# A change to a kernel

A Trainium2 kernel in raw Bass. Each change is traced through the code before it is run; then its result is given, and at the end why.

## The inputs

From the reference program:

~~~python
D_MODEL = 1024
BATCH = 1
SEQ = 256
DEPTH = 1
GRID_W = 64
ATT_HEADS = 8
ATT_KV_HEADS = 2
ATT_HEAD_DIM = 64
ATT_WIDTH = ATT_HEADS * ATT_HEAD_DIM
ATT_KV_WIDTH = ATT_KV_HEADS * ATT_HEAD_DIM
ROPE_AXIS_DIM = ATT_HEAD_DIM // 2
ROPE_THETA = 10000.0
Q_BLOCK = 128
HG_HEADS = 4
HG_F_DIM = 128
HG_I_DIM = 128
HG_F_WIDTH = HG_HEADS * HG_F_DIM
HG_WIDTH = HG_HEADS * HG_I_DIM
HG_CHUNK = 64
MIN_FORGET = 1e-6
N_BRANCHES = 2
N_EXPERTS = 16
EC_CAPACITY_FACTOR = 2
EXPERT_FF = 2048
NORM_EPS = 1e-6
IN_SPLITS = (ATT_WIDTH, ATT_KV_WIDTH, ATT_KV_WIDTH,
             HG_F_WIDTH, HG_F_WIDTH, HG_F_WIDTH,
             HG_WIDTH, HG_WIDTH,
             N_BRANCHES * D_MODEL)
IN_WIDTH = sum(IN_SPLITS)
DEPTH_2 = 2
CHUNK = 64
N_A_LAYERS = DEPTH_2 // 2
N_B_LAYERS = DEPTH_2 - N_A_LAYERS
GMLP_BLOCK = 128
GMLP_WIDTH = D_MODEL
GMLP_GROUPS = 8
GMLP_GROUP_DIM = GMLP_WIDTH // GMLP_GROUPS
ATTN_HEADS = 16
HEAD_DIM = D_MODEL // ATTN_HEADS
LEFT_CHUNKS = 8
REL_CLIP = 256
def setup_inputs(seed=0):
    out = dict(first_inputs(seed))
    for name, value in second_inputs(seed + 1).items():
        if name != "x":
            out[name + "_2"] = value
    return out
def setup_inputs(seed=0):
    import zlib
    import numpy as np
    out = dict(_drawn_inputs(seed))
    spreads = {}
    factors = {'ada_b': 3.686,
     'norm_mix_w': 8.0,
     'norm_ffn_w': 7.706,
     'q_norm_w': 8.0,
     'k_norm_w': 8.0,
     'hg_norm_w': 8.0,
     'a_ln_b_2': 133.734,
     'norm_g_2': 2.909,
     'a_ln_g_2': 27.558,
     'a_b_s_2': 24.627,
     'kv_norm_g_2': 6.173,
     'b_rel_bias_2': 2.816}
    for name, (base, spread) in spreads.items():
        noise = np.random.default_rng([zlib.crc32(name.encode()), seed]).standard_normal(out[name].shape)
        drawn = base * np.exp(spread * noise) if base else spread * noise
        out[name] = __import__('jax').numpy.asarray(drawn.astype(out[name].dtype))
    for name, factor in factors.items():
        out[name] = (out[name] * factor).astype(out[name].dtype)
    return out
~~~

## The kernel

This version passes the check below. Parts that the changes do not touch are left out, as marked.

~~~python
from contextlib import ExitStack
import concourse.bass as bass
from concourse import mybir
F32 = mybir.dt.float32
F32R = mybir.dt.float32r
BF16 = mybir.dt.bfloat16
U32 = mybir.dt.uint32
I16 = mybir.dt.int16
ALU = mybir.AluOpType
ACT = mybir.ActivationFunctionType
AX = mybir.AxisListType.X
P = 128
S = 256
T = S // P
D = 1024
KD = D // P
NB = 512
SLOT = KD * NB
# ... lines 19 to 23 left out
HG, HGD = 4, 128
LEVELS = 9
NE, CAP, FF = 16, 32, 2048
PER_EXPERT = 12
FFH = 4096
FJ = FFH // NB
BHEADS, BHD = 16, 64
EPS, LN_EPS, MIN_F = 1e-6, 1e-5, 1e-6
NEG = -1e30
# ... lines 33 to 44 stand in the diff
    + [("og", 2, 0), ("W8", 2, 1), ("PT00", 2, 2), ("PT01", 2, 3), ("pv00", 1, 2), ("pv01", 1, 3), ("adc7", 1, 0), ("ada8", 1, 0)]
    + [("W9", 2, 1)]
    + [("PT10", 2, 2), ("PT11", 2, 3), ("adc8", 1, 0), ("pv10", 1, 2), ("pv11", 1, 3), ("ada9", 1, 0), ("ohgT", 2, 2)]
    + [("ada4", 1, 3), ("adc9", 1, 0), ("W10", 2, 3), ("adr4", 1, 2), ("ada5", 1, 0)]
    + [("ya0", 2, 1), ("adr5", 1, 2), ("ya1", 2, 0), ("yh0", 2, 2), ("yh1", 2, 3)]
    + [("mTa", 2, 0), ("mTb", 2, 1), ("ada10", 1, 2), ("mo0", 2, 2), ("adr10", 1, 0), ("mo1", 2, 3), ("ada11", 1, 2)]
# ... lines 51 to 54 left out
    + [("bs2", 2, 0), ("bT0", 2, 3), ("bs3", 2, 0), ("bq1", 2, 1), ("bT2", 2, 2), ("bo0", 1, 3), ("bT3", 2, 0), ("bs1", 2, 1)]
    + [("bo23", 1, 2), ("bs4", 2, 0), ("bmt0", 2, 3), ("bs5", 2, 1), ("bT1", 2, 2), ("bT4", 2, 0), ("bo1", 1, 2), ("bo45", 1, 0)]
    + [("bT5", 2, 1), ("bmt1", 2, 1), ("nT5t0", 2, 2), ("nT5t1", 2, 0), ("up10", 2, 0), ("up11", 2, 2)]
)
JOB_AT = {job[0]: i for i, job in enumerate(JOBS)}
PAIR = [job[2] if len(job) > 2 else i % 4 for i, job in enumerate(JOBS)]
# ... lines 61 to 67 stand in the diff
)
A_SLABS = [("v0", "v0"), ("v1", "v1"), ("u0", "u0"), ("u1", "u1"), ("am0", "am0"), ("am1", "am1")]
B_SLABS = [(j, j) for j in ("bv0", "bv1", "bk0", "bq0", "bk1", "bq1", "bm0", "bm1")]
N_FIRST = len(FIRST_SLABS)
N_EXPERT = NE * PER_EXPERT
AT_EXPERT = N_FIRST
# ... lines 74 to 79 left out
def cut_of(name):
    if name in ("W0", "W1", "W2", "bk0", "bk1", "bq0", "bq1"):
        return "n", (None, name)
    if name in ("att", "hg"):
        job = {"att": "ya", "hg": "yh"}[name]
# ... lines 85 to 153 left out
def build(nc, A, out):
    with ExitStack() as ctx:
        def sb(name, shape, dt=F32):
            return ctx.enter_context(nc.sbuf_tensor(name, shape, dt))
        def sem(name):
            return ctx.enter_context(nc.semaphore(name))
        PS = ctx.enter_context(nc.psum_tensor("PS", [P, 8, NB], F32))
# ... lines 161 to 169 left out
        hT = [sb(f"hT{i}", [P, KD, S], F32R) for i in range(2)]
        consts = sb("consts", [P, C_END])
        vcol = sb("vcol", [P, P])
        modc = sb("modc", [P, 48])
        aff1 = sb("aff1", [P, KD])
        aff2 = sb("aff2", [P, KD])
        crep = sb("crep", [P, KD, 32])
        csil = sb("csil", [P, KD])
# ... lines 178 to 182 left out
        vrow = tmp[:, 0:P]
# ... lines 184 to 187 left out
        small = sb("small", [P, 256])
# ... lines 189 to 200 left out
        part = at(32, 2 * NB).rearrange("p (b n) -> p b n", b=2)
# ... lines 202 to 267 left out
        bias = at(48, 4096).rearrange("p (h m) -> p h m", h=BHEADS)
        psum_full = [sem(f"psum_full{i}") for i in range(4)]
        psum_drained = [sem(f"psum_drained{i}") for i in range(4)]
        slab_in = [sem(f"slab_in{i}") for i in range(R + 4)]
        chunk_high, chunk_low = sem("chunk_high"), sem("chunk_low")
        half_done, chunk_used = sem("half_done"), sem("chunk_used")
        high_out = sem("high_out")
        slot_passed = sem("slot_passed")
        slab_done = sem("slab_done")
        ident_in, tables_in, x_in, rows_in, wr_in = (
            sem(n) for n in ("ident_in", "tables_in", "x_in", "rows_in", "wr_in"))
        vrow_in, vrow_in2 = sem("vrow_in"), sem("vrow_in2")
        bias1_in, ln_in, ws_in, bias_in, out_written = (
            sem(n) for n in ("bias1_in", "ln_in", "ws_in", "bias_in", "out_written"))
        grow_in = [sem(f"grow_in{i}") for i in range(2)]
        filled = sem("filled")
        norm_ssq, norm_var, norm_std, norm_rstd = (sem(n) for n in ("norm_ssq", "norm_var", "norm_std", "norm_rstd"))
# ... lines 285 to 292 stand in the diff
        qk_var, qk_std, qk_rstd = (sem(n) for n in ("qk_var", "qk_std", "qk_rstd"))
        qk_ready = [sem(f"qk_ready{t}") for t in range(T)]
        row_max, row_exp, prob_ready = (sem(n) for n in ("row_max", "row_exp", "prob_ready"))
        hgate_ready, o_ssq, o_var, o_std, ohg_ready = (
            sem(n) for n in ("hgate_ready", "o_ssq", "o_var", "o_std", "ohg_ready"))
        merged_ready, yh_tile = sem("merged_ready"), sem("yh_tile")
        r_max, r_exp, r_ready, top_ready = (sem(n) for n in ("r_max", "r_exp", "r_ready", "top_ready"))
        xe_ready, silu_ready, hid_ready, hid_turned, hidT_ready, ye_ready, comb_done = (
            sem(n) for n in ("xe_ready", "silu_ready", "hid_ready", "hid_turned", "hidT_ready", "ye_ready", "comb_done"))
        ln_var, ln_std, ln_ready = (sem(n) for n in ("ln_var", "ln_std", "ln_ready"))
        post_ssq, post_var, post_std = (sem(n) for n in ("post_ssq", "post_var", "post_std"))
        relu_ready, sqr_ready, sqr_high, hidden_ready = (
            sem(n) for n in ("relu_ready", "sqr_ready", "sqr_high", "hidden_ready"))
        shifted, low_out = sem("shifted"), sem("low_out")
        kv_low, q_high = sem("kv_low"), sem("q_high")
        oatt_high, oatt_low, bd_in, wsT_ready = (
            sem(n) for n in ("oatt_high", "oatt_low", "bd_in", "wsT_ready"))
        rows_picked, rows_scaled, rows_out = (sem(n) for n in ("rows_picked", "rows_scaled", "rows_out"))
        dve_step, pool_step = sem("dve_step"), sem("pool_step")
        grow_free, bias_masked = sem("grow_free"), sem("bias_masked")
        sums_inverted, sum_rows_out, out_high, out_low = (
            sem(n) for n in ("sums_inverted", "sum_rows_out", "out_high", "out_low"))
        X_MIX, X_EXP, X_GM, X_F0, X_AT = (4 * i for i in range(1, 6))
        def pair(job):
            return PAIR[JOB_AT[job]]
# ... lines 318 to 320 left out
        def bank(job, b):
            return PS[:, 2 * pair(job) + b, :]
        def wait_full(eng, job):
            eng.wait_ge(psum_full[pair(job)], NTH[JOB_AT[job]])
        def wait_drained(eng, job):
            eng.wait_ge(psum_drained[pair(job)], DRAINED[JOB_AT[job]])
        def wait_slab(eng, n):
            eng.wait_ge(slab_in[slot_of(n)], ARRIVED[n])
        def slot(n):
            i = slot_of(n)
            if i == R + 3:
                return hX[:, :]
            if i >= R:
                return at(48 if i == R + 2 else 16 * (i - R), SLOT)
            return ring_a[:, i, :] if i < RS else ring_b[:, i - RS, :]
# ... lines 336 to 365 left out
        def high_count(job, b):
            return 2 * SPLIT_JOBS.index(job) + b + 1
# ... lines 368 to 372 left out
        def hankel(table):
            v = table[0, :, 129:129 + S]
            return bass.AP(tensor=v.tensor, offset=v.offset, ap=[[1, P], [table.shape[2], BHEADS], [1, S]])
        def turned_round(t):
            return slice(S - 1 - t * P, S - 1 - (t + 1) * P if t == 0 else None, -1)
        def paired(k):
# ... lines 379 to 385 stand in the diff
                   (V_BS, A["a_b_s_2"][0]), (V_LB, A["hg_lower_bounds"][0].rearrange("a (h p) -> (a h) p", p=P))]
        def softmax_of(n):
            units = 8 if n < 2 else 4
            i = 8 * B_POS[n]
            pr = bp[B_POS[n] % 4].rearrange("p (u w) -> p u w", u=units)
            return units, pr, soft[:, i:i + units], soft[:, 48 + i:48 + i + units]
        def out_and_sums(job):
            v = banks(job)
            return (v[:, :, 0:S], v[:, :, S:NB]) if len(job) == 4 else (v[:, 0, :], v[:, 1, :])
# ... lines 395 to 399 left out
        def first_rows(half, b):
            return (at(40, 1024) if half else tmp)[:, b * NB:(b + 1) * NB]
        def rotate(eng, link, t, scratch):
# ... lines 403 to 416 left out
            eng.tensor_tensor(x2, r[2], r[3], ALU.add).then_inc(qk_ready[t], 1)
        block = ctx.enter_context(nc.Block())
        @block.sync
        def _(sp):
            def slab_free(n):
                before = BEFORE[n]
                if n == AT_EXPERT:
                    wait_full(sp, "ya1")
                elif n == AT_EXPERT + 1:
                    wait_full(sp, "yh1")
                    sp.wait_ge(merged_ready, 4)
                elif n == AT_EXPERT + 2:
                    wait_full(sp, "rt")
                elif AT_EXPERT + RS <= n < AT_EXPERT + R:
                    wait_used(sp, C_A - 1)
                elif before is None:
                    return
                elif before in LAST_CHUNK:
                    sp.wait_ge(chunk_low, LAST_CHUNK[before] + 1)
                elif before < AT_EXPERT:
                    wait_full(sp, FIRST_SLABS[before][1])
                else:
                    sp.wait_ge(slab_done, done_count(before))
            def load(n, src, k=KD, dst=None):
                slab_free(n)
# ... lines 442 to 456 stand in the diff
                    load(n, columns(A["w_in"][0], W_COLS[name]))
                elif name in ("att", "hg"):
                    load(n, A[f"w_branch_{name}"][0].rearrange("(k p) n -> p k n", p=P), 4)
                else:
                    load(n, columns(A["w_out"][0], int(name[3:]) * NB))
            def expert_slab(e, i):
                if i < 8:
                    w = A["w_exp_gate"] if i < 4 else A["w_exp_up"]
                    return w[0, e, (i % 4) * 256:(i % 4 + 1) * 256, :].rearrange("(p k) n -> p (k n)", k=2)
                return A["w_exp_down"][0, e, (i - 8) * NB:(i - 7) * NB, :].rearrange("(p q) n -> p (q n)", q=4)
            def load_expert(e, i):
                n = AT_EXPERT + e * PER_EXPERT + i
                load(n, expert_slab(e, i), dst=slot(n))
# ... lines 470 to 473 left out
            with sp.Fori(1, NE - 1) as e:
                for i in range(PER_EXPERT):
                    ahead = R + i
                    sp.wait_ge(slab_done, e * PER_EXPERT + (i + 1))
                    sp.sem_inc(slot_passed, 1)
                    at_slot = AT_EXPERT + PER_EXPERT + ahead % PER_EXPERT
                    src = expert_slab(e + ahead // PER_EXPERT, ahead % PER_EXPERT)
                    sp.dma_start(slot(at_slot), src).then_inc(slab_in[slot_of(at_slot)], 16)
# ... lines 482 to 496 left out
            for name, _ in B_SLABS:
                w = {"bk": A["w_k_2"], "bv": A["w_v_2"], "bq": A["b_w_q_2"][0], "bm": A["b_w_o_2"][0]}[name[:2]]
                load(SLAB_AT[name], columns(w, int(name[-1]) * NB))
            mlp_slabs(1)
            for t in range(T):
                for half in range(2):
                    cols = slice(half * NB, (half + 1) * NB)
                    sp.wait_ge(x_ready, X_AT + 2 * t + half + 1)
                    sp.dma_start(out[0, t * P:(t + 1) * P, cols], x[:, t, cols]).then_inc(out_written, 16)
            sp.wait_ge(out_written, 64)
        @block.gpsimd
        def _(pool):
            steps = [0]
            def link(ins):
# ... lines 511 to 527 stand in the diff
            pool.dma_start(wqk[:, 0:64], A["q_norm_w"][0].partition_broadcast(P)).then_inc(rows_in, 16)
            pool.dma_start(wqk[:, 64:128], A["k_norm_w"][0].partition_broadcast(P)).then_inc(rows_in, 16)
            pool.dma_start(hgw[:, :], A["hg_norm_w"][0].partition_broadcast(P)).then_inc(rows_in, 16)
            pool.wait_ge(lb_ready, 1)
            for d, (f, k) in enumerate(((PF, gkf), (PB, gkb))):
                wait_drained(pool, f"W{d + 1}")
                for h in range(HG):
                    c = d * HG + h
                    pool.tensor_scalar(f[:, h, :], f[:, h, :], small[:, 8 + c:9 + c], small[:, c:c + 1],
                                       ALU.mult, ALU.add).then_inc(forget_ready, 1)
                for h in range(HG):
                    c = d * HG + h
                    pool.tensor_scalar(k[:, h, :], k[:, h, :], small[:, 8 + c:9 + c], small[:, 236:237],
                                       ALU.mult, ALU.add).then_inc(k_ready, 1)
            def sums(lv):
# ... lines 543 to 550 left out
                pool.tensor_tensor(xfl, xfl, pfr[:, :, s - 1:s].broadcast_to(wide), ALU.add).then_inc(sums_ready, 1)
# ... lines 552 to 554 left out
                pool.tensor_tensor(xbr, xbr, pbl[:, :, 0:1].broadcast_to(wide), ALU.add).then_inc(sums_ready, 1)
                pool.wait_ge(exp_ready, taken + 3)
                pool.wait_ge(sums_ready, summed + 1)
                pool.tensor_tensor(pfr, pfr, pfl[:, :, s - 1:s].broadcast_to(wide), ALU.add).then_inc(sums_ready, 1)
                pool.wait_ge(exp_ready, taken + 4)
                pool.wait_ge(sums_ready, summed + 2)
                pool.tensor_tensor(pbl, pbl, pbr[:, :, 0:1].broadcast_to(wide), ALU.add).then_inc(sums_ready, 1)
# ... lines 562 to 569 left out
            pool.dma_start(gate1, A["ada_b"][0, 2 * D:3 * D].partition_broadcast(P)).then_inc(bias1_in, 16)
            pool.dma_start(gate2, A["ada_b"][0, 5 * D:6 * D].partition_broadcast(P)).then_inc(bias1_in, 16)
            pool.wait_ge(x_ready, X_MIX)
            pool.dma_start(blockdiag, A["blockdiag"]).then_inc(bd_in, 16)
            wait_full(pool, "adr11")
            pool.dma_start(lng, A["a_ln_g_2"][0].partition_broadcast(P)).then_inc(ln_in, 16)
            pool.dma_start(ws, A["a_w_s_2"][0].rearrange("g i j -> i g j")).then_inc(ws_in, 16)
# ... lines 577 to 579 left out
            pool.dma_start(lnb, A["a_ln_b_2"][0].partition_broadcast(P)).then_inc(ln_in, 16)
            for n, row in enumerate((A["norm_g_2"][0, 1], A["norm_g_2"][0, 3],
                                     A["norm_g_2"][1, 1], A["norm_g_2"][1, 3])):
# ... lines 583 to 586 left out
                pool.dma_start(grows[n], row.partition_broadcast(P)).then_inc(grow_in[n % 2], 16)
                if n == 1:
                    wait_used(pool, C_BV)
                    pool.dma_start(bias[:, :, :], hankel(A["b_rel_bias_2"])).then_inc(bias_in, 16)
                    pool.wait_ge(bias_in, 16)
                    pool.memset(bias[0:64, :, 0:64], NEG).then_inc(bias_masked, 1)
# ... lines 593 to 599 stand in the diff
            nexts = [0]
            def split_to(last):
                while nexts[0] <= last:
                    c = nexts[0]
                    nexts[0] += 1
                    wait_slab(act, CHUNKS[c][0])
                    if C_A <= c < C_A + NC + 1:
                        act.wait_ge(slab_done, N_EXPERT - NC + BUF[c] + 1 if BUF[c] < NC else 10)
                    elif c == FIRST_ON_BIAS:
                        wait_drained(act, "bs3")
                    elif PREV[c] is not None:
                        wait_used(act, PREV[c])
                    act.activation(part_of(c, 0), raw(c), ACT.Copy).then_inc(chunk_high, 1)
            def x_half(n, t, half):
                return PS[:, 4 + 2 * t + half, :] if n == 2 else x[:, t, half * NB:(half + 1) * NB]
            def squares(n, t, counts=None):
                if n == 2:
                    act.wait_ge(comb_done, t + 1)
                for half in range(2):
                    if counts:
                        act.wait_ge(x_ready, counts[half])
                    i = 4 * n + 2 * t + half
                    if i:
                        act.wait_ge(norm_ssq, i)
                    act.activation(junk[:, NB:D], x_half(n, t, half), ACT.Square,
                                   accum_out=ssq[:, n, t, half:half + 1]).then_inc(norm_ssq, 1)
            def root(n, t):
                act.wait_ge(norm_var, 2 * n + t + 1)
                act.activation(std[:, n, t:t + 1], ssq[:, n, t, 0:1], ACT.Sqrt).then_inc(norm_std, 1)
                act.wait_ge(norm_rstd, 2 * n + t + 1)
                act.activation(xn[:, t, NB:D], x_half(n, t, 1), ACT.Copy, scale=rstd[:, n, t:t + 1])\
                    .then_inc(xn_ready[1], 1)
            def norm(n, t, counts=None):
                squares(n, t, counts)
                root(n, t)
            def by_tile(before, t):
                return [before + 2 * t + 1, before + 2 * t + 2]
            def turn_out(jobs, scale=None, shift=None):
                for half, job in enumerate(jobs):
                    wait_full(act, job)
                    for b in range(2):
                        k0 = 4 * half + 2 * b
                        if scale is None:
                            ins = act.activation(hT[0][:, k0:k0 + 2, :].rearrange("p k s -> p (k s)"), bank(job, b), ACT.Copy)
                        for kk in range(2 if scale is not None else 0):
                            k = k0 + kk
                            ins = act.activation(hT[0][:, k, :], bank(job, b)[:, kk * S:(kk + 1) * S], ACT.Identity,
                                                 scale=scale[:, k:k + 1], bias=shift[:, k:k + 1] if shift is not None else 0.0)
                        ins.then_inc(high_out, 1)
# ... lines 649 to 668 stand in the diff
                                             scale=aff1[:, k:k + 1], bias=modc[:, k:k + 1])
                    ins.then_inc(high_out, 1)
            act.wait_ge(aff_ready, 1)
# ... lines 672 to 677 stand in the diff
                for b in range(2):
                    src = bank(job, b).rearrange("p (h s) -> p h s", h=2)
                    act.activation(k[:, 2 * b:2 * b + 2, :], src, ACT.Sigmoid, scale=-1.0)
                    act.activation(f[:, 2 * b:2 * b + 2, :], src, ACT.Sigmoid).then_inc(psum_drained[pair(job)], 1)
                split_to(CHUNK_OF["W2" if job == "W1" else "W0"] + 3)
# ... lines 683 to 688 left out
            def levels(lv):
# ... lines 690 to 696 left out
                for i, (dst, side, src) in enumerate(pieces):
                    if lv > 1:
                        act.wait_ge(sums_ready, 4 * (lv - 2) + i + 1)
                    act.activation(split(dst[lv % 2], s)[side], split(src, s)[side], ACT.Exp).then_inc(exp_ready, 1)
            def softmax(n, job):
                act.wait_ge(row_max, n + 1)
                src = banks(job).rearrange("p b n -> p (b n)").rearrange("p (u w) -> p u w", u=4)
                for u in range(4):
                    i = 4 * n + u
                    ins = act.activation(prob[n][:, u, :], src[:, u, :], ACT.Exp, scale=0.125,
                                         bias=small[:, 204 + i:205 + i], accum_out=small[:, 220 + i:221 + i])
# ... lines 708 to 717 left out
            wait_full(act, "W0")
            for b in range(2):
                act.activation(gq[:, 2 * b:2 * b + 2, :], bank("W0", b).rearrange("p (h s) -> p h s", h=2), ACT.Silu)\
                    .then_inc(psum_drained[pair("W0")], 1)
# ... lines 722 to 753 left out
            for t in range(T):
                act.activation(hgate[:, t, :], bank("W6", t), ACT.Silu).then_inc(psum_drained[pair("W6")], 1)
# ... lines 756 to 785 left out
            for i in range(2):
                act.activation(ohgR[0][:, 2 * i:2 * i + 2, :].rearrange("p i s -> p (i s)"), bank("ohgT", i),
                               ACT.Copy).then_inc(high_out, 1)
# ... lines 789 to 796 left out
            act.wait_ge(aff_ready, 2)
            for half, job in enumerate(("nT1a", "nT1b")):
                wait_full(act, job)
                for kk in range(2):
                    k = 4 * half + 2 + kk
                    ins = act.activation(hF[:, k, :], bank(job, 1)[:, kk * S:(kk + 1) * S], ACT.Identity,
                                         scale=aff2[:, k:k + 1], bias=modc[:, 24 + k:25 + k])
                ins.then_inc(psum_drained[pair(job)], 1)
            act.wait_ge(r_max, 1)
            for t in range(T):
                ins = act.activation(eprob[:, t, :], bank("rl", 0)[:, t * NE:(t + 1) * NE], ACT.Exp,
                                     bias=small[:, 160 + t:161 + t], accum_out=small[:, 162 + t:163 + t])
            ins.then_inc(r_exp, 1)
            def expert(e, first=False):
                act.wait_ge(slab_done, e * PER_EXPERT + 4)
                act.activation(sg, PS[:, 0, :], ACT.Silu).then_inc(silu_ready, 1)
# ... lines 813 to 817 left out
                act.activation(hidT.rearrange("p i m -> p (i m)"), PS[:, 0, :], ACT.Copy).then_inc(hidT_ready, 1)
# ... lines 819 to 824 left out
            def turn_tile(job, t, scale=None, dst=hT):
                wait_full(act, job)
                cols = slice(t * P, (t + 1) * P)
                for b in range(2):
# ... lines 829 to 831 left out
                    for kk in range(4 if scale is not None else 0):
                        k = 4 * b + kk
                        ins = act.activation(dst[0][:, k, cols], bank(job, b)[:, kk * P:(kk + 1) * P], ACT.Identity,
                                             scale=scale[:, k:k + 1])
                    ins.then_inc(high_out, 1)
# ... lines 837 to 932 left out
            def kv_tile(t):
                job = f"nT4t{t}"
                wait_full(act, job)
                for k in range(KD):
                    ins = act.activation(hR[0][:, k, turned_round(t)], bank(job, k // 4)[:, k % 4 * P:(k % 4 + 1) * P],
                                         ACT.Identity, scale=vcol[:, V_KV + k:V_KV + k + 1])
                    if k % 4 == 3:
                        ins.then_inc(high_out, 1)
# ... lines 941 to 951 left out
            for t in range(T):
                act.wait_ge(kv_low, t + 1)
                for k in range(KD):
                    ins = act.activation(hT[0][:, k, t * P:(t + 1) * P],
                                         bank(f"nT4t{t}", k // 4)[:, k % 4 * P:(k % 4 + 1) * P], ACT.Identity,
                                         scale=vcol[:, V_GB0 + k:V_GB0 + k + 1])
# ... lines 958 to 1018 left out
        def _(dve):
# ... lines 1020 to 1032 left out
            def mean_square(n, t):
# ... lines 1034 to 1036 left out
                dve.tensor_scalar(s0, s0, 1.0 / D, EPS, ALU.mult, ALU.add).then_inc(norm_var, 1)
            def rescale(n, t):
# ... lines 1039 to 1041 left out
                src = PS[:, 4 + 2 * t, :] if n == 2 else x[:, t, 0:NB]
# ... lines 1043 to 1047 left out
            def turn_out(jobs, scale=None, shift=None, dst=hT):
                for half, job in enumerate(jobs):
                    for b in range(2):
                        dve.wait_ge(high_out, high_count(job, b))
                        k0 = 4 * half + 2 * b
                        high = dst[0][:, k0:k0 + 2, :].rearrange("p k s -> p (k s)").bitcast(F32)
                        low = dst[1][:, k0:k0 + 2, :].rearrange("p k s -> p (k s)")
# ... lines 1055 to 1062 left out
                        else:
                            if half:
                                dve.wait_ge(low_out, b + 1)
# ... lines 1066 to 1071 left out
            def copy_out(job, dst, b):
                wait_full(dve, job)
                dve.tensor_copy(dst, bank(job, b)).then_inc(psum_drained[pair(job)], 1)
            def ada_part(s):
                copy_out(f"ada{s}", part2 if 6 <= s < 10 else part[:, s % 2, :], 0)
            def ada_col(s):
                job = f"adc{s}"
                wait_full(dve, job)
                dve.tensor_tensor(modc[:, 4 * s:4 * s + 4], bank(job, 0)[:, 0:4], vcol[:, V_AB + 4 * s:V_AB + 4 * s + 4],
                                  ALU.add).then_inc(psum_drained[pair(job)], 1)
            def ada_row(s, dst):
                job = f"adr{s}"
                wait_full(dve, job)
                dve.tensor_tensor(dst, dst, bank(job, 0), ALU.add).then_inc(psum_drained[pair(job)], 1)
            wait_full(dve, "vecT")
            link(dve.tensor_copy(vcol[:, :], bank("vecT", 0)[:, 0:P]))
            pairs = bank("vecT", 0)[:, P:P + 24].rearrange("p (a r) -> p r a", a=2)
            dve.tensor_copy(vcol[:, V_NF:V_NF + 8].rearrange("p (r a) -> p r a", a=2), pairs[:, 0:4])
            link(dve.tensor_copy(vcol[:, V_AB + 24:V_AB + 40].rearrange("p (r a) -> p r a", a=2), pairs[:, 4:12]))
            dve.tensor_tensor(small[:, 16:24], vcol[:, V_LB:V_LB + 8], vcol[:, V_LB:V_LB + 8], ALU.subtract)\
                .then_inc(lb_in, 1)
            dve.sem_inc(psum_drained[pair("vecT")], 1)
            dve.wait_ge(c_silu, 1)
            for k in range(KD):
                ins = dve.tensor_copy(crep[:, k, :], csil[:, k:k + 1].broadcast_to([P, 32]))
            ins.then_inc(crep_ready, 1)
            for t in range(T):
                mean_square(0, t)
            for t in range(T):
                rescale(0, t)
            dve.wait_ge(lb_exp, 1)
            link(dve.reciprocal(small[:, 32:40], small[:, 24:32]))
# ... lines 1104 to 1135 stand in the diff
                dve.wait_ge(high_out, high_count("nT0b", b))
                dve.wait_ge(shifted, b + 1)
                dve.tensor_tensor(low, first_rows(1, b), high.bitcast(F32), ALU.subtract)\
                    .then_inc(psum_drained[pair("nT0b")], 1)
            split_to(3)
            def factors(lv):
                dve.wait_ge(exp_ready, 4 * lv)
                if lv == 1:
                    wait_drained(dve, "W0")
                dve.tensor_tensor(EQ[lv % 2], EQ[lv % 2], gq, ALU.mult).then_inc(factors_ready, 1)
            def scores(lv):
                job = f"lv{lv}"
                wait_full(dve, job)
                for t in range(T):
                    src = bank(job, t).rearrange("p (h s) -> p h s", h=HG)
                    if lv == 0:
                        dve.tensor_copy(AT[:, t, t], src).then_inc(psum_drained[pair(job)], 1)
                    else:
                        m = masks[:, (lv - 1) * P:lv * P].unsqueeze(1).broadcast_to([P, HG, P])
                        dve.copy_predicated(AT[:, t, t], m, src).then_inc(psum_drained[pair(job)], 1)
# ... lines 1156 to 1161 left out
            dve.tensor_tensor(EK[0], gkf, gkb, ALU.add).then_inc(factors_ready, 1)
            dve.wait_ge(tables_in, 16)
# ... lines 1164 to 1176 left out
            for t in range(T):
# ... lines 1178 to 1180 left out
                dve.tensor_scalar(small[:, 60 + 10 * t:70 + 10 * t], small[:, 60 + 10 * t:70 + 10 * t],
                                  1.0 / AHD, EPS, ALU.mult, ALU.add).then_inc(qk_var, 1)
# ... lines 1183 to 1208 left out
            dve.tensor_copy(akT, bank("kT", 0)[:, 0:S]).then_inc(psum_drained[pair("kT")], 1)
# ... lines 1210 to 1212 left out
            def maxima(n, job):
                wait_full(dve, job)
                m = small[:, 204 + 4 * n:208 + 4 * n]
                src = banks(job).rearrange("p b n -> p (b n)").rearrange("p (u w) -> p u w", u=4)
                link(dve.tensor_reduce(m, src, AX, ALU.max))
                dve.tensor_scalar(m, m, -0.125, None, ALU.mult).then_inc(row_max, 1)
            def normalise(n, job):
# ... lines 1220 to 1222 left out
                dve.tensor_tensor(prob[n], prob[n], rs.unsqueeze(2).broadcast_to([P, 4, S]), ALU.mult).then_inc(prob_ready, 1)
            def half_of_turned(n, job):
                copy_out(job, ptr[n % 2][:, 0:NB], 0)
            def attended(job, t, g):
                wait_full(dve, job)
                dst = oattT.rearrange("p (i s) -> p i s", i=4)[:, 2 * g:2 * g + 2, t * P:(t + 1) * P]
                src = bank(job, 0)[:, 0:S].rearrange("p (i s) -> p i s", i=2)
                dve.tensor_copy(dst, src).then_inc(psum_drained[pair(job)], 1)
# ... lines 1231 to 1240 left out
            dve.tensor_scalar(small[:, 140:148], small[:, 140:148], 1.0 / HGD, EPS, ALU.mult, ALU.add).then_inc(o_var, 1)
# ... lines 1242 to 1267 left out
            dve.tensor_tensor(oattR[1].rearrange("p i s -> p (i s)"), oattT,
                              oattR[0].rearrange("p i s -> p (i s)").bitcast(F32), ALU.subtract).then_inc(oatt_low, 1)
            for i in range(2):
                dve.wait_ge(high_out, high_count("ohgT", i))
                dve.tensor_tensor(ohgR[1][:, 2 * i:2 * i + 2, :].rearrange("p i s -> p (i s)"), bank("ohgT", i),
                                  ohgR[0][:, 2 * i:2 * i + 2, :].rearrange("p i s -> p (i s)").bitcast(F32),
                                  ALU.subtract).then_inc(psum_drained[pair("ohgT")], 1)
# ... lines 1275 to 1599 left out
            def b_scores(n):
# ... lines 1601 to 1607 left out
                for g in range(2):
                    add = bias.rearrange("p (b g) m -> p g b m", g=2)[:, g, b0:b0 + per, 0:width]
                    dve.scalar_tensor_tensor(out=pr[:, g * per:(g + 1) * per, :],
                                             in0=bank(job, g).rearrange("p (u w) -> p u w", u=per), scalar=0.125,
                                             in1=add, op0=ALU.mult, op1=ALU.add).then_inc(psum_drained[pair(job)], 1)
# ... lines 1613 to 1627 left out
            def attended(k, job):
                dve.wait_ge(out_high, k + 1)
                dve.tensor_tensor(out_blocks(job, 1), bout.rearrange("p (b s) -> p b s", b=4), out_blocks(job, 0).bitcast(F32),
                                  ALU.subtract).then_inc(out_low, 1)
# ... lines 1632 to 1672 left out
        def _(pe):
            mm = nc.tensor.matmul
            def begin(job):
                i = JOB_AT[job]
                if NTH[i] > 1:
                    pe.wait_ge(psum_drained[PAIR[i]], DRAINED[i] - JOBS[i][1])
            def end(ins, job):
                ins.then_inc(psum_full[pair(job)], 1)
# ... lines 1681 to 1745 left out
            def turned(job, act, between=lambda: None, second=lambda: None):
                begin(job)
                for half in range(2):
                    c = CHUNK_OF[job] + half
                    pe.wait_ge(chunk_low, c + 1)
                    for b in range(2):
                        for i in range(KD):
                            if (half, b, i) == (0, 0, KD // 2):
                                second()
                            ins = mm3(bank(job, half)[:, b * S:(b + 1) * S],
                                      [part_of(c, j)[:, i, b * P:(b + 1) * P] for j in range(2)],
                                      [a[:, i, :] for a in act], start=i == 0, stop=i == KD - 1)
# ... lines 1758 to 1760 left out
                end(ins, job)
            def ada_part(s):
                job, n = f"ada{s}", SLAB_AT[f"ada{s}"]
                begin(job)
                wait_slab(pe, n)
                for i in range(2):
                    for j in range(4):
# ... lines 1768 to 1773 stand in the diff
                wait_drained(pe, f"ada{s}")
                for i in range(4):
                    ins = mm(bank(job, 0)[:, i:i + 1],
                             part2[:, paired(i)] if s >= 6 else part[:, s % 2, i * P:(i + 1) * P],
                             mean32[:, 0:1],
                             start=True, stop=True)
                end(ins, job)
            def ada_row(s):
                job = f"adr{s}"
                begin(job)
# ... lines 1784 to 1807 stand in the diff
                begin(job)
                if lv == 0:
                    spin_into(4, bank(job, 1)[:, 0:S])
                if lv:
                    pe.wait_ge(exp_ready, 4 * lv - 2)
                pe.wait_ge(factors_ready, lv + 1)
                queries = EQ[lv % 2] if lv else gq
                if lv == 0:
                    wait_drained(pe, "W0")
                for t in range(T):
                    for h in range(HG):
                        qry = t if lv < LEVELS - 1 else 1 - t
                        ins = mm(bank(job, t)[:, h * P:(h + 1) * P], EK[lv % 2][:, h, t * P:(t + 1) * P],
# ... lines 1821 to 1860 left out
            turned("W1", hT, second=lambda: wait_drained(pe, "nT0b"))
# ... lines 1862 to 1946 left out
            pe.wait_ge(tables_in, 16)
# ... lines 1948 to 2080 left out
            def mlp(layer, n, then=None):
                squares, turned = layer * FJ, layer * (FJ - 2)
# ... lines 2083 to 2095 left out
                def up(j, half, c):
                    pe.wait_ge(chunk_low, c + 1)
                    w = [part_of(c, i) for i in range(2)]
                    if half == 0:
                        pe.wait_ge(relu_ready, squares + j - 1)
# ... lines 2101 to 2255 left out
def constants():
    import numpy as np
    c = np.zeros((P, C_END), np.float32)
    i = np.arange(P)
    c[:, C_ID:C_ID + P] = np.eye(P)
    parted = i[:, None] ^ i[None, :]
    masks = np.concatenate([(parted >> lv) == 1 for lv in range(7)], axis=1).astype(np.int16)
    c[:, C_MASK:C_MASK + 7 * P // 2] = masks.view(np.float32)
    c[:, C_IOTA:C_IOTA + S] = np.arange(S)[None, :]
    for t in range(T):
        tok = t * P + i
        c[:, C_TOK + t] = tok
        inv = np.float32(10000.0) ** (-np.arange(0, 32, 2, dtype=np.float32) / np.float32(32))
        pos = np.stack([(tok // 64), (tok % 64)], axis=1).astype(np.float32)
# ... lines 2270 to 2275 stand in the diff
    import numpy as _np
    import concourse.bacc as _bacc
    from concourse.bass_utils import run_bass_kernel_spmd as _run
    nc = _bacc.Bacc("TRN2", target_bir_lowering=False, num_devices=1)
    arrays, aps = {}, {}
    consts, blockdiag = constants()
    own = {"consts": consts, "blockdiag": blockdiag}
# ... lines 2283 to 2286 left out
    out = nc.dram_tensor("out_0_dram", (1, S, D), F32, kind="ExternalOutput").ap()
# ... lines 2288 to 2290 left out
~~~

## The check

Each version is built for the chip and then run in the instruction-level simulator with its race detector on. The run must end, and the outputs must be finite and agree with the reference within bounds. A version can fail by a data race, a semaphore race, a deadlock, NaN or inf, wrong values, a read of memory that it has not written, or a refusal by the build. The simulator fills memory that was never written with NaN and refuses most reads of bytes that still belong to an earlier tile.

## Change 1, to the kernel above

~~~diff
--- before.py
+++ after.py
@@ -33,12 +33,12 @@
 TINY_K = 1e-30
 C_ID, C_MASK, C_IOTA, C_TOK, C_ROPE = 0, 128, 576, 832, 834
 C_SUM = 962
-C_END = 978
+C_SEL = 978
+C_END = 994
 V_C, V_NM, V_NF, V_GA0, V_GA2, V_GB0, V_GB2, V_KV, V_BS, V_LB, V_AB = (8 * i for i in range(11))
 JOBS = (
     [("vecT", 1)]
-    + [(j, 1) for j in ("ada0", "ada1", "adc0", "adc1", "ada2", "adc2")]
-    + [("nT0a", 2), ("nT0b", 2), ("ada3", 1), ("adc3", 1), ("W1", 2, 3), ("W2", 2, 0), ("W0", 2, 1)]
+    + [("mod1", 1, 1), ("nT0a", 2, 3), ("nT0b", 2, 0), ("mcol1", 1, 2), ("W1", 2, 3), ("W2", 2, 0), ("W0", 2, 1)]
     + [("W4", 2, 3), ("lv0", 2, 2), ("lv1", 2, 0), ("lv2", 2, 2), ("W5", 2, 1), ("lv3", 2, 0), ("W3", 2, 3), ("lv4", 2, 2)]
     + [("lv5", 2, 0), ("W6", 2, 1), ("lv6", 2, 2), ("lv7", 2, 0), ("ada6", 1, 1), ("W7", 2, 3), ("lv8", 2, 2)]
     + [("qT", 2, 0), ("kT", 1, 1), ("adc6", 1, 1), ("ada7", 1, 2), ("sc00", 2, 0), ("sc01", 2, 1), ("sc10", 2, 2), ("sc11", 2, 3)]
@@ -61,7 +61,7 @@
 NTH = [PAIR[:i + 1].count(p) for i, p in enumerate(PAIR)]
 DRAINED = [sum(job[1] for j, job in enumerate(JOBS) if PAIR[j] == PAIR[i] and j <= i) for i in range(len(JOBS))]
 FIRST_SLABS = (
-    [(f"ada{i}", f"ada{i}") for i in range(4)]
+    [(f"ada{i}", "mod1") for i in range(4)]
     + [(n, n) for n in ("W1", "W2", "W0", "W4", "W5", "W3", "W6", "W7", "ada6", "W8", "ada7")]
     + [(n, n) for n in ("W9", "ada8", "ada9", "W10", "ada4")] + [("att", "ya1"), ("ada5", "ada5"), ("hg", "yh1")]
     + [("out0", "mo0"), ("ada10", "ada10"), ("ada11", "ada11"), ("out1", "mo1")]
@@ -285,8 +285,8 @@
         xn_ready = [sem(f"xn_ready{h}") for h in range(2)]
         tile_full = sem("tile_full")
         x_ready = sem("x_ready")
-        crep_ready, c_silu, lb_in, lb_exp, lb_ready, aff_ready = (
-            sem(n) for n in ("crep_ready", "c_silu", "lb_in", "lb_exp", "lb_ready", "aff_ready"))
+        c_in, crep_ready, c_silu, lb_in, lb_exp, lb_ready, aff_ready = (
+            sem(n) for n in ("c_in", "crep_ready", "c_silu", "lb_in", "lb_exp", "lb_ready", "aff_ready"))
         forget_ready, log_in, log_ready, k_ready = (sem(n) for n in ("forget_ready", "log_in", "log_ready", "k_ready"))
         exp_ready, sums_ready, factors_ready = (sem(n) for n in ("exp_ready", "sums_ready", "factors_ready"))
         qk_sq = sem("qk_sq")
@@ -379,7 +379,7 @@
             return bass.ds(2 * P * (k // 2) + k % 2, P, step=2)
         def by_rows(v):
             return v.rearrange("(k p) -> k p", p=P)
-        VECTORS = [(V_AB, by_rows(A["ada_b"][0])), (V_C, by_rows(A["c"][0])), (V_NM, by_rows(A["norm_mix_w"][0])),
+        VECTORS = [(V_AB, by_rows(A["ada_b"][0])), (V_NM, by_rows(A["norm_mix_w"][0])),
                    (V_NF, by_rows(A["norm_ffn_w"][0])), (V_GA0, by_rows(A["norm_g_2"][0, 0])),
                    (V_GA2, by_rows(A["norm_g_2"][0, 2])), (V_GB0, by_rows(A["norm_g_2"][1, 0])),
                    (V_GB2, by_rows(A["norm_g_2"][1, 2])), (V_KV, by_rows(A["kv_norm_g_2"])),
@@ -442,15 +442,20 @@
                 sp.dma_start(kn(n, k) if dst is None else dst, src).then_inc(slab_in[slot_of(n)], 16)
             def columns(w, n0, width=NB):
                 return w[:, n0:n0 + width].rearrange("(k p) n -> p k n", p=P)
-            for v, src in VECTORS[:4]:
+            sp.dma_start(small[:, 244:252], A["c"][0].rearrange("(p k) -> p k", k=KD)).then_inc(c_in, 16)
+            for v, src in VECTORS[:3]:
                 sp.dma_start(vrow[v:v + src.shape[0], :], src).then_inc(vrow_in, 16)
             sp.dma_start(vpair[0:4, :], A["norm_ffn_w"][0].rearrange("(r c) -> r c", c=2 * P)).then_inc(vrow_in, 16)
             sp.dma_start(vpair[4:12, :], A["ada_b"][0, 3 * D:5 * D].rearrange("(r c) -> r c", c=2 * P))\
                 .then_inc(vrow_in, 16)
+            ada_rows = A["ada_w"][0].rearrange("(p k) n -> p k n", k=KD)
             for name, _ in FIRST_SLABS:
                 n = SLAB_AT[name]
-                if name.startswith("ada"):
-                    load(n, columns(A["ada_w"][0], int(name[3:]) * NB))
+                if name in ("ada0", "ada1", "ada2", "ada3"):
+                    load(n, ada_rows[:, 2 * n:2 * n + 2, 0:4 * NB], 2)
+                elif name.startswith("ada"):
+                    n0 = int(name[3:]) * NB
+                    load(n, ada_rows[:, :, n0:n0 + NB])
                 elif name == "W5":
                     load(n, columns(A["w_in"][0], W_COLS[name], 256), dst=kn(n)[:, :, 0:256])
                 elif name.startswith("W"):
@@ -511,17 +516,17 @@
                 steps[0] += 1
                 ins.then_inc(pool_step, 1)
                 pool.wait_ge(pool_step, steps[0])
+            pool.memset(vrow[V_C:V_C + 8, :], 0.0).then_inc(filled, 1)
             pool.memset(mean32[:, :], 1.0 / 32).then_inc(filled, 1)
-            for v, src in VECTORS[8:]:
+            for v, src in VECTORS[7:]:
                 pool.dma_start(vrow[v:v + src.shape[0], :], src).then_inc(vrow_in2, 16)
             pool.memset(zrow[:, :], 0.0).then_inc(filled, 1)
             link(pool.memset(wr[:, :, :], 0.0))
             link(pool.memset(small[:, 236:237], TINY_K))
-            for b in range(2):
-                high, low = (h[:, 2 * b:2 * b + 2, :].rearrange("p k s -> p (k s)") for h in hT)
-                pool.wait_ge(high_out, high_count("nT0a", b))
-                pool.wait_ge(psum_drained[pair("nT0a")], DRAINED[JOB_AT["nT0a"]] - 1 + b)
-                pool.tensor_tensor(low, first_rows(0, b), high.bitcast(F32), ALU.subtract).then_inc(low_out, 1)
+            high, low = (h[:, 2:4, :].rearrange("p k s -> p (k s)") for h in hT)
+            pool.wait_ge(high_out, high_count("nT0a", 1))
+            pool.wait_ge(psum_drained[pair("nT0a")], DRAINED[JOB_AT["nT0a"]] - 1)
+            pool.tensor_tensor(low, first_rows(0, 1), high.bitcast(F32), ALU.subtract).then_inc(low_out, 1)
             for a in range(2):
                 pool.dma_start(wr.rearrange("p (q a) e -> p q a e", a=2)[:, :, a, 0:NE],
                                A["w_router"][0].rearrange("(q p a) e -> p q a e", p=P, a=2)[:, :, a]).then_inc(wr_in, 16)
@@ -593,7 +598,7 @@
         @block.scalar
         def _(act):
             act.dma_start(ident, A["consts"][:, C_ID:C_ID + P]).then_inc(ident_in, 16)
-            for v, src in VECTORS[4:8]:
+            for v, src in VECTORS[3:7]:
                 act.dma_start(vrow[v:v + src.shape[0], :], src).then_inc(vrow_in, 16)
             act.dma_start(x[:, :, :], A["x"][0].rearrange("(t p) d -> p t d", p=P)).then_inc(x_in, 16)
             act.dma_start(consts[:, P:C_END], A["consts"][:, P:C_END]).then_inc(tables_in, 16)
@@ -649,20 +654,18 @@
             def copy_out(job, dst, b):
                 wait_full(act, job)
                 act.activation(dst, bank(job, b), ACT.Copy).then_inc(psum_drained[pair(job)], 1)
-            wait_full(act, "vecT")
+            act.wait_ge(c_in, 16)
+            act.activation(csil[:, :], small[:, 244:252], ACT.Silu).then_inc(c_silu, 1)
+            act.wait_ge(x_in, 16)
+            for t in range(T):
+                squares(0, t)
+            for t in range(T):
+                root(0, t)
             act.wait_ge(lb_in, 1)
-            act.activation(csil[:, :], vcol[:, V_C:V_C + 8], ACT.Silu).then_inc(c_silu, 1)
-            act.wait_ge(x_in, 16)
-            for t in range(T):
-                squares(0, t)
-            for t in range(T):
-                root(0, t)
             act.activation(small[:, 24:32], small[:, 16:24], ACT.Exp).then_inc(lb_exp, 1)
             def first_high(half, job):
                 wait_full(act, job)
                 for b in range(2):
-                    if half:
-                        act.wait_ge(shifted, b + 1)
                     for kk in range(2):
                         k = 4 * half + 2 * b + kk
                         ins = act.activation(hT[0][:, k, :], bank(job, b)[:, kk * S:(kk + 1) * S], ACT.Identity,
@@ -672,6 +675,13 @@
             first_high(0, "nT0a")
             split_to(0)
             first_high(1, "nT0b")
+            for b in range(2):
+                for kk in range(2):
+                    k = 4 + 2 * b + kk
+                    c = slice(kk * S, (kk + 1) * S)
+                    ins = act.activation(first_rows(1, b)[:, c], bank("nT0b", b)[:, c], ACT.Identity,
+                                         scale=aff1[:, k:k + 1], bias=modc[:, k:k + 1])
+                ins.then_inc(shifted, 1)
             split_to(3)
             for job, f, k in (("W1", PF, gkf), ("W2", PB, gkb)):
                 wait_full(act, job)
@@ -1104,32 +1114,28 @@
             link(dve.tensor_tensor(small[:, 32:40], small[:, 24:32], small[:, 32:40], ALU.mult))
             link(dve.tensor_tensor(small[:, 0:8], small[:, 32:40], small[:, 32:40], ALU.subtract))
             dve.tensor_scalar(small[:, 8:16], small[:, 0:8], -1.0, 1.0, ALU.mult, ALU.add).then_inc(lb_ready, 1)
-            ada_part(0)
-            ada_part(1)
-            ada_col(0)
-            ada_col(1)
-            ada_part(2)
-            ada_col(2)
-            ada_part(3)
-            ada_col(3)
-            wait_drained(dve, "adc3")
-            wait_drained(dve, "adc2")
+            copy_out("mod1", part[:, 0, :], 0)
+            wait_full(dve, "mcol1")
+            dve.tensor_tensor(modc[:, 0:16].rearrange("p (j i) -> p i j", j=4),
+                              bank("mcol1", 0)[:, 0:16].rearrange("p (i j) -> p i j", j=4),
+                              vcol[:, V_AB:V_AB + 16].rearrange("p (j i) -> p i j", j=4), ALU.add)\
+                .then_inc(psum_drained[pair("mcol1")], 1)
+            wait_drained(dve, "mcol1")
             dve.scalar_tensor_tensor(out=aff1[:, :], in0=modc[:, 8:16], scalar=1.0, in1=vcol[:, V_NM:V_NM + 8],
                                      op0=ALU.add, op1=ALU.mult).then_inc(aff_ready, 1)
-            def first_shift(half, job):
-                wait_full(dve, job)
-                for b in range(2):
-                    if half == 0:
-                        dve.wait_ge(high_out, high_count(job, b))
-                    for kk in range(2):
-                        k = 4 * half + 2 * b + kk
-                        c = slice(kk * S, (kk + 1) * S)
-                        ins = dve.tensor_scalar(first_rows(half, b)[:, c], bank(job, b)[:, c], aff1[:, k:k + 1], modc[:, k:k + 1],
-                                                ALU.mult, ALU.add)
-                    ins.then_inc(shifted if half else psum_drained[pair(job)], 1)
             dve.wait_ge(aff_ready, 1)
-            first_shift(1, "nT0b")
-            first_shift(0, "nT0a")
+            wait_full(dve, "nT0a")
+            for b in (1, 0):
+                for kk in range(2):
+                    k = 2 * b + kk
+                    c = slice(kk * S, (kk + 1) * S)
+                    ins = dve.tensor_scalar(first_rows(0, b)[:, c], bank("nT0a", b)[:, c], aff1[:, k:k + 1], modc[:, k:k + 1],
+                                            ALU.mult, ALU.add)
+                ins.then_inc(psum_drained[pair("nT0a")], 1)
+            high, low = (h[:, 0:2, :].rearrange("p k s -> p (k s)") for h in hT)
+            dve.wait_ge(high_out, high_count("nT0a", 0))
+            wait_drained(dve, "nT0a")
+            dve.tensor_tensor(low, first_rows(0, 0), high.bitcast(F32), ALU.subtract).then_inc(low_out, 1)
             split_to(0)
             for b in range(2):
                 high, low = (h[:, 4 + 2 * b:6 + 2 * b, :].rearrange("p k s -> p (k s)") for h in hT)
@@ -1768,6 +1774,14 @@
                         ins = mm(PS[32 * j:32 * j + 32, 2 * pair(job), :], crep[:, 2 * j + i, :], kn(n)[:, 2 * j + i, :],
                                  start=i == 0, stop=i == 1)
                 end(ins, job)
+            def mod_slab(q):
+                wait_slab(pe, q)
+                w = slot(q).rearrange("p (a n) -> p a n", a=2)
+                for a in range(2):
+                    for j in range(4):
+                        ins = mm(PS[32 * j:32 * j + 32, 2 * pair("mod1"), :], crep[:, 2 * q + a, :],
+                                 w[:, a, j * NB:(j + 1) * NB], start=q == 0 and a == 0, stop=q == 3 and a == 1)
+                return ins
             def ada_col(s):
                 job = f"adc{s}"
                 begin(job)
@@ -1784,24 +1798,29 @@
                 wait_drained(pe, f"ada{s}")
                 end(mm(bank(job, 0), mean32[:, :], part[:, s % 2, :], start=True, stop=True), job)
             pe.wait_ge(ident_in, 16)
-            pe.wait_ge(vrow_in, 16 * 10)
+            pe.wait_ge(vrow_in, 16 * 9)
             pe.wait_ge(vrow_in2, 16 * 3)
+            pe.wait_ge(filled, 1)
             begin("vecT")
             for a in range(2):
                 nc.tensor.transpose(bank("vecT", 0)[:, P + 12 * a:P + 12 * a + 12], vpair[:, bass.ds(a, P, step=2)],
                                     consts[0:12, C_ID:C_ID + 12])
             end(nc.tensor.transpose(bank("vecT", 0)[:, 0:P], vrow[:, :], ident), "vecT")
             pe.wait_ge(crep_ready, 1)
-            pe.wait_ge(filled, 2)
-            ada_part(0)
-            ada_part(1)
-            ada_col(0)
-            ada_col(1)
-            ada_part(2)
-            ada_col(2)
+            pe.wait_ge(filled, 3)
+            begin("mod1")
+            mod_slab(0)
             norm(0)
-            ada_part(3)
-            ada_col(3)
+            for q in range(1, 4):
+                ins = mod_slab(q)
+            end(ins, "mod1")
+            begin("mcol1")
+            wait_drained(pe, "mod1")
+            pe.wait_ge(tables_in, 16)
+            for i in range(4):
+                ins = mm(bank("mcol1", 0)[:, 4 * i:4 * i + 4], part[:, 0, i * P:(i + 1) * P], consts[:, C_SEL:C_SEL + 4],
+                         start=True, stop=True)
+            end(ins, "mcol1")
             pe.wait_ge(low_out, 2)
             def level(lv):
                 job = f"lv{lv}"
@@ -2270,6 +2289,7 @@
         ang = (pos[:, :, None] * inv.astype(np.float32)).reshape(P, 32)
         c[:, C_ROPE + 64 * t:C_ROPE + 64 * t + 32] = np.cos(ang)
         c[:, C_ROPE + 64 * t + 32:C_ROPE + 64 * t + 64] = np.sin(ang)
+    c[:, C_SEL:C_SEL + 4] = (np.arange(P)[:, None] // 32 == np.arange(4)[None, :]) / 32
     c[:, C_SUM:C_SUM + NE] = np.arange(P)[:, None] % 32 == np.arange(NE)[None, :]
     return c, np.repeat(np.eye(NE, dtype=np.float32) * 32, CAP, axis=1)
 def kernel(**inputs):
~~~

### Trace

1. Hunks in order.
- Constants: adds `C_SEL` = 978 and `C_END` = 994. JOBS: `ada0..3`/`adc0..3` become `mod1` (pair 1) and `mcol1` (pair 2); `nT0a` and `nT0b` name pairs 3 and 0.
- `FIRST_SLABS`: four slabs now release on `mod1`. New semaphore `c_in`. `VECTORS` loses `V_C`.
- SP: `c` goes to `small[:, 244:252]`; ada weights are read as `(p k) n`.
- Pool: zeroes `vrow[0:8]`; subtracts only half b=1 of `nT0a`.
- ACT: `VECTORS[3:7]`; `csil` comes from `small`; the `shifted` wait goes; ACT writes `first_rows(1, b)`.
- DVE: one `mod1` copy and one `mcol1` add; the `nT0a` shift runs b=1 then b=0; DVE subtracts b=0.
- PE: `mod_slab`, `mcol1`, new wait counts.
- Host: `C_SEL` columns.

2. Vector rows. `VECTORS` now holds AB, NM, NF, then GA0, GA2, GB0, GB2, then KV, BS, LB. The slices `[:3]`, `[3:7]`, `[7:]` cover all ten. On `vrow_in` there are 3 + 2 (`vpair`) + 4 = 9 DMAs, matching `16 * 9`; on `vrow_in2`, 3. Are rows 0..7 of `vrow` unwritten when the transpose reads 128 rows? The first Pool memset fills them, and `pe.wait_ge(filled, 1)` needs that memset. The later `filled, 3` covers `mean32` and `zrow`. Closed.

3. `c` path. `c_in` reaches 16, ACT computes `csil`, DVE waits `c_silu` and fills `crep`. Column k of `crep` holds feature 8p+k. The slabs use `rearrange("(p k) n -> p k n", k=KD)`, the same map, for the first four slabs and for every later `ada` slab. Contractions match.

4. `mod1` values. Slab q holds `[128, 2, 2048]`, 4096 elements, equal to SLOT = 8·512. For q=0, a=0 each j writes partitions 32j..32j+31 of bank 2 with start set; q=3, a=1 stops. Does one j's start clear another's bits? The Trainium skill's PSUM page gives the zero region as the bank times the quadrants written, so the four j are independent. `norm(0)`, between slabs 0 and 1, goes to pairs 3 and 0, banks 6, 7, 0 and 1, not bank 2.

5. `mcol1` values. `part[32j+r, 0, n]` is mod[512j+n]. `C_SEL` is 1/32 where p//32 equals the column, so output column 4i+j is mod[512j+128i+m]. The DVE add maps it to `modc` column 4j+i, feature (4j+i)·128+m, and takes `V_AB` in the same order. Correct. PE waits `tables_in` before `C_SEL`, and `wait_drained(pe, "mod1")` before `part`. The add has one PSUM input, which is legal.

6. Deadlock at the start. ACT: `csil`, squares, roots, then `lb_in`. DVE: vecT copies, `lb_in`, `crep`, mean squares, rescales, then `lb_exp`. ACT's roots need `norm_var` and `norm_rstd`, which come before DVE's `lb_exp` wait; the exponent follows the roots. PE needs `crep_ready`, then `xn_ready` for `norm(0)`, then finishes `mod1`, which DVE copies after `lb_ready`. No cycle.

7. Drain counts. vecT 1 on pair 0; `nT0b` begins at drained ≥ 1, which `dve.sem_inc` gives. `mod1` 1, `mcol1` 1. `nT0a` 2, from two DVE shift groups. `nT0b` 2, from DVE's later subtracts after `high_out` and `shifted`. All agree with JOBS.

8. Low halves of `nT0a`. Pool waits drained ≥ 1 on pair 3; only DVE's shifts increment it so far and b=1 is first, so `first_rows(0, 1)` is ready. DVE waits for both before reading `first_rows(0, 0)`. Each also waits its `high_out` count. `low_out` gets one increment from each engine, and PE needs 2, so their order is immaterial there.

9. Can W1 overwrite pair 3 while ACT still reads `nT0a`? `begin("W1")` waits drained ≥ 2, which DVE's shifts now reach without ACT. But PE has already passed `pe.wait_ge(low_out, 2)`, and Pool's share needs `high_count("nT0a", 1)`, after all ACT reads of `nT0a`. Closed by that wait.

10. `nT0b`. ACT does `first_high(1)` and then the shifted copy into `first_rows(1, b)`, both on ACT; DVE reads only SBUF after `shifted`. Banks 0 and 1 have one reader. DVE's earlier vecT reads of bank 0 precede the drain that lets `nT0b` begin. Clean.

11. `nT0a`, banks 6 and 7. ACT, after `aff_ready` and full, reads bank 6 twice (k=0, 1), then bank 7 twice (k=2, 3), 256 columns each. DVE, after the same two conditions, reads bank 7 twice, then bank 6 twice: `for b in (1, 0):` with `bank("nT0a", b)[:, c]` in all four quadrants. Is there a wait between the engines at the crossing? The removed text had `if half == 0: dve.wait_ge(high_out, high_count(job, b))` before DVE's read of each bank. The new loop has none, and ACT's `first_high` waits only on `wait_full(act, job)`. DVE's `high_out` wait stands after both shift groups.

12. Does the opposite order separate them by itself? Both start together on different banks. If DVE ends its two reads of bank 7 first, it enters bank 6 while ACT is there; if ACT ends first, it enters bank 7 while DVE is there. Only equal times avoid both. The skill's PSUM page counts ScalarE-read against VectorE-read on one bank × quadrant as `PSUM_COLLISION`, even on disjoint columns, with wrong data read. The old `act.wait_ge(shifted, b + 1)` guarded only such a read pair on `nT0b`, since `first_high` does not read `first_rows`. The passing code therefore ordered exactly these accesses.

13. Remaining places. `small[:, 244:252]` is clear of the printed columns up to 236; other uses lie in omitted lines. `part[:, 0, :]` is rewritten by DVE for `ada4` only after DVE waited `mcol1` full, so PE has finished reading it.

14. Weighing. Values, counts and waits otherwise hold. The one fault is the unordered ACT and DVE reading of banks 6 and 7 in `nT0a`, met early, before any wrong value could reach an output. The doubt is whether the check reports two reads of one bank. The forecast is a PSUM bank conflict, reported as a data race.

Verdict before the run: it fails with a data race (chance of passing: 33 in 100).

### Result

The version failed with a data race.

~~~text
PsumBankConflict: PSUM bank conflict (core 0): Activation READ(PS) and the earlier DVE READ(PS) both use PSUM bank 7, partitions 0-31, and nothing orders them: the earlier instruction is DVE instruction #29 and engine Activation is only synchronized with DVE instructions through #27.
Prior Instruction I-1617 : DVE TensorScalarPtr out=[dt.float32@tmp_set+768:[[1024, 128], [1, 256]]] in=[dt.float32@PS_set+3840:[[4096, 128], [1, 256]], dt.float32@aff1_set+3:[[8, 128], [1, 1]], dt.float32@modc_set+3:[[48, 128], [1, 1]]] op0=AluOpType.mult reverse0=False op1=AluOpType.add reverse1=False apply_transpose=False is_tensor_scalar_addr=False is_scalar_tensor_tensor=False is_tensor_tensor_scan=False negate_second_output=False  update:S[psum_drained3]++1
Current Instruction I-539 : ACT Activation out=[dt.float32r@hT0_set+512:[[2048, 128], [1, 256]]] in=[dt.float32@PS_set+3584:[[4096, 128], [1, 256]], dt.float32@modc_set+2:[[48, 128], [1, 1]], dt.float32@aff1_set+2:[[8, 128], [1, 1]], 0] func=ActivationFunctionType.Identity 
~~~

## Trying a fix

Step 11 found it: ACT's PS+3584 read is `nT0a` k=2, DVE's PS+3840 is k=3, both bank 7. One `high_out` wait at `high_count("nT0a", 1)` before DVE's loop covers bank 6 too and keeps the b=1-first order that Pool's drained wait relies on.

~~~diff
--- before.py
+++ after.py
@@ -1126,4 +1126,5 @@
             dve.wait_ge(aff_ready, 1)
             wait_full(dve, "nT0a")
+            dve.wait_ge(high_out, high_count("nT0a", 1))
             for b in (1, 0):
                 for kk in range(2):
~~~

Every DVE read of banks 6 and 7 now follows ACT's last read of `nT0a`. ACT reaches those reads without the DVE shifts, so no cycle arises, and no count changes. The later `high_out` increments come from ACT in order. What remains is a fault the early stop hid, such as a left-out user of `tmp`, of `at(40, 1024)` or of columns 244 to 251 of `small`; that seems the smaller risk. Chance of passing: 80 in 100.

The patched version passed the check.

The run confirms the cause: with the one wait the check passes; the patched version was not run on a chip. The patch cures the fault but adds more order than needed. DVE's bank 7 reads now also follow ACT's bank 6 reads, so the `nT0a` overlap of ACT with the DVE shifts is given up. The later `dve.wait_ge(high_out, high_count("nT0a", 0))` is now redundant. The forecast's doubts about `tmp`, `at(40, 1024)` and `small` rested on left-out lines.

## Why change 1 failed

The deciding rule comes from the Trainium skill's PSUM page: a ScalarE read and a VectorE read of one bank × quadrant must not overlap, even on disjoint columns. By that page, reads that overlap in time raise `PSUM_COLLISION` on the chip and mostly return wrong data. Before the change, `dve.wait_ge(high_out, high_count(job, b))` stood before DVE's reads of each `nT0a` bank and protected them.

The trace in hindsight. Steps 11 and 12 decided it: opposite bank orders, and the removed `high_out` wait. The result settles step 14's doubt whether the check reports two reads of one bank, and the patched version shows that a wait on ACT's completed reads is enough.

Step 12 is too strong in "Both start together" and "Only equal times avoid both": the two engines wait for the same conditions, but that does not fix when each starts, and an engine late enough would also avoid the overlap. Whatever the timing, the accesses stay unordered, which is what the check objects to.

Step 13 leaned on left-out lines for `small` and for the later user of `part[:, 0, :]`. The trace named no second fault, and the patched version met none in the check.

To carry over. When two of the engines PE, ACT and DVE access the same PSUM bank in the same 32-partition quadrant, check that something orders their accesses, even where both only read and their columns differ. Taking the banks in opposite orders does not supply that order.
